# A change to a kernel

A Trainium2 kernel in Tile for eight cores. Each change is traced through the code before it is run; then its result is given, and at the end why.

## The reference

~~~python
import math
import jax, jax.numpy as jnp
from jax import lax
import numpy as np
D_MODEL = 1024
BATCH = 1
SEQ = 1024
DEPTH = 2
N_MIXERS = 2
N_META = 16
POOL_WINDOWS = (2, 4, 8, 16)
N_POOL_GROUPS = len(POOL_WINDOWS)
POOL_GC = D_MODEL // N_POOL_GROUPS
HEAD_DIM = 64
N_HEADS = D_MODEL // (2 * HEAD_DIM)
V_DIM = 2 * HEAD_DIM
Q_BLOCK = 128
N_BUCKETS = 32
MAX_DISTANCE = 128
D_FF = ((8 * D_MODEL + 3 * 256 - 1) // (3 * 256)) * 256
N_POOL_LAYERS = (DEPTH + 1) // 2
N_ATTN_LAYERS = DEPTH // 2
RMS_EPS = 1e-6
NEG_INF = -1e30
kernel_name = "hybrid_pool_diffattn_swiglu"
def rms_norm(x, g):
    xf = x.astype(jnp.float32)
    y = xf * lax.rsqrt(jnp.mean(xf * xf, axis=-1, keepdims=True) + RMS_EPS)
    return (y * g.astype(jnp.float32)).astype(x.dtype)
def pool_mixer(h, w_groups, scale):
    B, L, D = h.shape
    hf = h.astype(jnp.float32)
    c0 = jnp.concatenate([jnp.zeros((B, 1, D), jnp.float32), jnp.cumsum(hf, axis=1)], axis=1)
    t = jnp.arange(L)
    outs = []
    for g, w in enumerate(POOL_WINDOWS):
        sl = slice(g * POOL_GC, (g + 1) * POOL_GC)
        cg = c0[:, :, sl]
        lead = jnp.concatenate([jnp.zeros((B, w - 1, POOL_GC), jnp.float32), cg[:, : L + 1 - w]], axis=1)
        cnt = jnp.minimum(t + 1, w).astype(jnp.float32)[None, :, None]
        pooled = (cg[:, 1:] - lead) / cnt - hf[:, :, sl]
        outs.append(pooled.astype(h.dtype) @ w_groups[g])
    return jnp.concatenate(outs, axis=-1) * scale
def t5_causal_bucket(rel):
    n = jnp.maximum(rel, 0)
    max_exact = N_BUCKETS // 2
    nf = jnp.maximum(n, max_exact).astype(jnp.float32)
    large = max_exact + (jnp.log(nf / max_exact) / math.log(MAX_DISTANCE / max_exact)
                         * (N_BUCKETS - max_exact)).astype(jnp.int32)
    large = jnp.minimum(large, N_BUCKETS - 1)
    return jnp.where(n < max_exact, n, large)
def diff_attention(h, w_qkv, w_o, lq1, lk1, lq2, lk2, subln_g, rel_bias, lambda_init):
    B, L, D = h.shape
    Lp = ((L + Q_BLOCK - 1) // Q_BLOCK) * Q_BLOCK
    pad = ((0, 0), (0, Lp - L), (0, 0))
    qkv = h @ w_qkv
    q, k, v = jnp.split(qkv, 3, axis=-1)
    q = jnp.pad(q, pad).reshape(B, Lp, N_HEADS, 2, HEAD_DIM).transpose(0, 2, 3, 1, 4)
    k = jnp.pad(k, pad).reshape(B, Lp, N_HEADS, 2, HEAD_DIM).transpose(0, 2, 3, 1, 4)
    v = jnp.pad(v, pad).reshape(B, Lp, N_HEADS, V_DIM).transpose(0, 2, 1, 3).astype(jnp.float32)
    lam = (jnp.exp(jnp.sum(lq1.astype(jnp.float32) * lk1.astype(jnp.float32)))
           - jnp.exp(jnp.sum(lq2.astype(jnp.float32) * lk2.astype(jnp.float32))) + lambda_init)
    scale = 1.0 / math.sqrt(HEAD_DIM)
    kpos = jnp.arange(Lp)
    def block(i):
        q0 = i * Q_BLOCK
        qb = lax.dynamic_slice_in_dim(q, q0, Q_BLOCK, axis=3)
        rel = (q0 + jnp.arange(Q_BLOCK))[:, None] - kpos[None, :]
        bias = rel_bias[t5_causal_bucket(rel)].astype(jnp.float32).transpose(2, 0, 1)
        s = jnp.einsum('bhmqd,bhmkd->bhmqk', qb, k).astype(jnp.float32) * scale + bias[None, :, None]
        s = jnp.where(rel >= 0, s, NEG_INF)
        p = jax.nn.softmax(s, axis=-1)
        a = p[:, :, 0] - lam * p[:, :, 1]
        return jnp.einsum('bhqk,bhkv->bhqv', a, v)
    o = lax.map(block, jnp.arange(Lp // Q_BLOCK))
    o = o.transpose(1, 0, 3, 2, 4).reshape(B, Lp, N_HEADS, V_DIM)[:, :L]
    o = rms_norm(o, subln_g) * (1.0 - lambda_init)
    return o.reshape(B, L, D).astype(h.dtype) @ w_o
def swiglu(h, w_gate, w_up, w_down):
    return (jax.nn.silu(h @ w_gate) * (h @ w_up)) @ w_down
def setup_float32(seed: int = 0) -> dict:
    key = jax.random.key(0)
    ks = jax.random.split(key, 20)
    f32 = jnp.float32
    nrm = lambda k, s, sc: jax.random.normal(k, s, f32) * sc
    D, F = D_MODEL, D_FF
    return {
        "x": nrm(ks[0], (BATCH, SEQ, D), 1.0),
        "meta_tokens": nrm(ks[1], (N_META, D), 1.0),
        "rel_bias": nrm(ks[2], (N_BUCKETS, N_HEADS), 0.5),
        "mix_norm_g": 1.0 + nrm(ks[3], (DEPTH, D), 0.05),
        "ffn_norm_g": 1.0 + nrm(ks[4], (DEPTH, D), 0.05),
        "pool_w": nrm(ks[5], (N_POOL_LAYERS, N_POOL_GROUPS, POOL_GC, POOL_GC), POOL_GC ** -0.5),
        "pool_scale": 1.0 + nrm(ks[6], (N_POOL_LAYERS, D), 0.1),
        "attn_w_qkv": nrm(ks[7], (N_ATTN_LAYERS, D, 3 * D), D ** -0.5),
        "attn_w_o": nrm(ks[8], (N_ATTN_LAYERS, D, D), D ** -0.5),
        "lambda_q1": nrm(ks[9], (N_ATTN_LAYERS, HEAD_DIM), 0.1),
        "lambda_k1": nrm(ks[10], (N_ATTN_LAYERS, HEAD_DIM), 0.1),
        "lambda_q2": nrm(ks[11], (N_ATTN_LAYERS, HEAD_DIM), 0.1),
        "lambda_k2": nrm(ks[12], (N_ATTN_LAYERS, HEAD_DIM), 0.1),
        "subln_g": 1.0 + nrm(ks[13], (N_ATTN_LAYERS, V_DIM), 0.05),
        "ffn_w_gate": nrm(ks[14], (DEPTH, D, F), D ** -0.5),
        "ffn_w_up": nrm(ks[15], (DEPTH, D, F), D ** -0.5),
        "ffn_w_down": nrm(ks[16], (DEPTH, F, D), F ** -0.5),
        "final_norm_g": 1.0 + nrm(ks[17], (D,), 0.05),
    }
def reference_float32(x, meta_tokens, rel_bias, mix_norm_g, ffn_norm_g, pool_w, pool_scale,
              attn_w_qkv, attn_w_o, lambda_q1, lambda_k1, lambda_q2, lambda_k2, subln_g,
              ffn_w_gate, ffn_w_up, ffn_w_down, final_norm_g):
    B = x.shape[0]
    meta = jnp.broadcast_to(meta_tokens.astype(x.dtype)[None], (B, N_META, D_MODEL))
    h = jnp.concatenate([meta, x], axis=1)
    for i in range(DEPTH):
        hn = rms_norm(h, mix_norm_g[i])
        j = i // N_MIXERS
        if i % N_MIXERS == 0:
            h = h + pool_mixer(hn, pool_w[j], pool_scale[j])
        else:
            lambda_init = 0.8 - 0.6 * math.exp(-0.3 * i)
            h = h + diff_attention(hn, attn_w_qkv[j], attn_w_o[j], lambda_q1[j], lambda_k1[j],
                                   lambda_q2[j], lambda_k2[j], subln_g[j], rel_bias, lambda_init)
        h = h + swiglu(rms_norm(h, ffn_norm_g[i]), ffn_w_gate[i], ffn_w_up[i], ffn_w_down[i])
    h = rms_norm(h, final_norm_g)
    return h[:, N_META:]
_drawn_inputs = setup_float32
def setup_float32(seed=0):
    import zlib
    import numpy as np
    out = dict(_drawn_inputs(seed))
    spreads = {}
    factors = {}
    for name, (base, spread) in spreads.items():
        noise = np.random.default_rng([zlib.crc32(name.encode()), seed]).standard_normal(out[name].shape)
        drawn = base * np.exp(spread * noise) if base else spread * noise
        out[name] = __import__('jax').numpy.asarray(drawn.astype(out[name].dtype))
    for name, factor in factors.items():
        out[name] = (out[name] * factor).astype(out[name].dtype)
    return out
def setup_inputs():
    return {k: jnp.asarray(v).astype(jnp.bfloat16) for k, v in setup_float32(0).items()}
def reference(**inputs):
    out = reference_float32(**{k: v.astype(jnp.float32) for k, v in inputs.items()})
    return jax.tree.map(lambda v: v.astype(jnp.bfloat16), out)
~~~

## The kernel

This version passes the check below.

~~~python
import math
from contextlib import ExitStack
import ml_dtypes
import numpy as np
import concourse.bass as bass
from concourse import mybir
from concourse.libnrt import ArmIdentity
from concourse.replica_groups import get_dma_mask_from_physical
BF = mybir.dt.bfloat16
F32 = mybir.dt.float32
A = mybir.AluOpType
AF = mybir.ActivationFunctionType
X = mybir.AxisListType.X
POOL = mybir.EngineType.Pool
GROUP = [list(range(8))]
WINDOWS = (2, 4, 8, 16)
D, FH, KT = 1024, 1408, 8
NF = FH // 128
EPS = 1e-6
LN_EXP = "natural_log_exp_and_others"
LAMBDA_INIT = 0.8 - 0.6 * math.exp(-0.3)
def input_shard_spec():
    return {}
def _bf(a):
    return np.ascontiguousarray(a).astype(ml_dtypes.bfloat16)
def _band_main():
    m = np.zeros((128, 5, 128), np.float32)
    k = np.arange(128)[:, None]
    n = np.arange(128)[None, :]
    for w, win in enumerate(WINDOWS):
        d = n - k
        m[:, w, :] = np.where((d >= 0) & (d < win), 1.0 / win, 0.0) - (d == 0)
    m[:, 4, :] = np.eye(128)
    return _bf(m.reshape(128, 640))
def _band_halo():
    out = np.zeros((8, 48, 5, 260), np.float32)
    for r in range(8):
        for half, owner in ((0, r), (1, r ^ 1)):
            base = half * 130
            halo = {}
            if owner == 0:
                for j in range(16):
                    halo[j - 16] = 32 + j
            else:
                for j in range(16):
                    halo[j - 16] = half * 16 + j
            for w, win in enumerate(WINDOWS):
                for n in range(15):
                    for k in range(n - win + 1, 0):
                        out[r, halo[k], w, base + n] += 1.0 / win
                for c in range(2):
                    t = 2 * owner + c
                    cnt = min(t + 1, win)
                    for k in range(max(0, t - win + 1), t + 1):
                        out[r, 32 + k, w, base + 128 + c] += 1.0 / cnt
                    out[r, 32 + t, w, base + 128 + c] -= 1.0
            for c in range(2):
                out[r, 32 + 2 * owner + c, 4, base + 128 + c] = 1.0
    return _bf(out.reshape(8, 48, 1300))
def _bucket(rel):
    n = np.maximum(rel, 0)
    nf = np.maximum(n, 16).astype(np.float32)
    large = 16 + (np.log(nf / np.float32(16)) / np.float32(math.log(8.0)) * np.float32(16)).astype(np.int32)
    return np.where(n < 16, n, np.minimum(large, 31))
def _bias_onehot():
    m = np.zeros((33, 384), np.float32)
    for z in range(384):
        rel = 255 - z
        if rel < 0:
            m[32, z] = -1e30
        else:
            m[_bucket(np.array(rel)), z] += 1.0
            m[31, z] -= 1.0
    return _bf(m)
def _pieces(lo, hi):
    while lo < hi:
        e = min(hi, (lo // 512 + 1) * 512)
        yield lo, e
        lo = e
def kernel(tc, ins, outs):
    nc = tc.nc
    pa_of = {}
    for k in range(128):
        arm = ArmIdentity(k, n=128)
        pa_of[arm.logical] = arm.pa
    class Ordered:
        def __init__(self, eng):
            self._eng = eng
        def __getattr__(self, name):
            fn = getattr(self._eng, name)
            def call(*a, **k):
                return tc.keep_in_program_order(fn(*a, **k))
            return call
    VE, AC, GP, SP = Ordered(nc.vector), Ordered(nc.scalar), Ordered(nc.gpsimd), Ordered(nc.sync)
    def mm(*a, **k):
        return tc.keep_in_program_order(nc.tensor.matmul(*a, **k))
    def act_set(name):
        tc.keep_in_program_order(nc.scalar.preload_act_table_set(name))
    def touch(dst, src):
        GP.tensor_copy(dst, src)
    nc.scalar.preload_act_table_set(LN_EXP)
    pid = nc.sync.partition_id()
    half = pid % 2
    partner = (pid // 2) * 2 + (1 - half)
    band_d = nc.inline_tensor(_band_main(), name="band_main")
    halo_d = nc.inline_tensor(_band_halo(), name="band_halo")
    oh_d = nc.inline_tensor(_bias_onehot(), name="bias_onehot")
    anti_d = nc.inline_tensor(_bf(np.eye(128)[::-1]), name="anti_ident")
    x, meta = ins["x"], ins["meta_tokens"]
    wg, wu, wd = ins["ffn_w_gate"], ins["ffn_w_up"], ins["ffn_w_down"]
    es = ExitStack()
    const = es.enter_context(tc.sbuf_pool(name="const", bufs=1))
    wpool = es.enter_context(tc.sbuf_pool(name="wpool", bufs=1))
    shared = es.enter_context(tc.sbuf_pool(name="shared", bufs=1))
    dram = es.enter_context(tc.tile_pool(name="dramp", bufs=1, space=bass.MemoryType.DRAM))
    hall = shared.tile([128, KT, 1040], BF, name="hall")
    recv = shared.tile([128, KT, 130], BF, name="recv")
    rall = shared.tile([128, 1040], F32, name="rall")
    oall = shared.tile([128, 8, 128], BF, name="oall")
    p0 = tc.sbuf_pool(name="p0", bufs=1)
    P0 = p0.__enter__()
    xo = P0.tile([128, D], BF, name="xo")
    xp = P0.tile([128, D], BF, name="xp")
    xh = P0.tile([128, D], BF, name="xh")
    VE.memset(xh[:], 0.0)
    band = const.tile([128, 5, 128], BF, name="band")
    halo = P0.tile([128, 5, 260], BF, name="halo")
    VE.memset(halo[:], 0.0)
    gv = const.tile([41, 128], BF, name="gv")
    pw = P0.tile([128, 4, 2, 256], BF, name="pw")
    x2 = x[0]
    AC.dma_start(out=band[:].rearrange("p a b -> p (a b)"), in_=band_d[:, :])
    AC.dma_start(out=xh[32:48, :], in_=meta[:, :])
    SP.dma_start(out=xo[:], in_=x2[bass.ds(pid * 128, 128), :])
    SP.dma_start(out=xp[:], in_=x2[bass.ds(partner * 128, 128), :])
    SP.dma_start(out=xh[0:16, :], in_=x2[bass.ds((pid * 128 + 1008) % 1024, 16), :])
    SP.dma_start(out=xh[16:32, :], in_=x2[bass.ds((partner * 128 + 1008) % 1024, 16), :])
    SP.dma_start(out=halo[0:48, :, :].rearrange("p a b -> p (a b)"), in_=halo_d[bass.ds(pid, 1), :, :].rearrange("o p f -> (o p) f"))
    GP.dma_start(out=gv[0:16, :], in_=ins["mix_norm_g"].rearrange("l (a b) -> (l a) b", b=128))
    GP.dma_start(out=gv[16:32, :], in_=ins["ffn_norm_g"].rearrange("l (a b) -> (l a) b", b=128))
    GP.dma_start(out=gv[32:40, :], in_=ins["pool_scale"][0].rearrange("(a b) -> a b", b=128))
    GP.dma_start(out=gv[40:41, :], in_=ins["subln_g"][:, :])
    SP.dma_start(out=pw[:], in_=ins["pool_w"][0].rearrange("g (k p) c -> p g k c", p=128))
    ident = band[:, 4, :]
    def wtile(name, shape, tag):
        return wpool.tile(shape, BF, name=name, tag=tag)
    CH = ((0, 256), (256, 640), (640, 1024), (1024, 1408))
    g0 = wtile("g0", [128, KT, FH], "wA")
    u0 = wtile("u0", [128, KT, FH], "wB")
    for a, b in CH:
        for t, w in ((g0, wg), (u0, wu)):
            SP.dma_start(out=t[:, :, a:b], in_=w[0].rearrange("(k p) f -> p k f", p=128)[:, :, bass.ds(half * FH + a, b - a)])
    d0 = wtile("d0", [128, NF, D], "wC")
    wd0 = wd[0].rearrange("(k p) f -> p k f", p=128)
    for a, b in ((0, 6), (6, 11)):
        SP.dma_start(out=d0[:, a:b, :], in_=wd0[:, bass.ds(half * NF + a, b - a), :])
    wqo = wtile("wqo", [128, NF * D], "wF")
    wqkv = wqo[:, 0:3072].rearrange("p (k f) -> p k f", k=KT)
    wo = wqo[:, 3072:11264].rearrange("p (k f) -> p k f", k=8)
    for j in range(3):
        SP.dma_start(out=wqkv[:, :, 128 * j:128 * j + 128], in_=ins["attn_w_qkv"][0].rearrange("(k p) f -> p k f", p=128)[:, :, bass.ds(pid * 128 + 1024 * j, 128)])
    relb = const.tile([33, 1], BF, name="relb")
    VE.memset(relb[:], 1.0)
    SP.dma_start(out=relb[0:32, :], in_=ins["rel_bias"][:, bass.ds(pid, 1)])
    anti = const.tile([128, 128], BF, name="anti")
    SP.dma_start(out=anti[:], in_=anti_d[:, :])
    oh = const.tile([33, 384], BF, name="oh")
    SP.dma_start(out=oh[:], in_=oh_d[:, :])
    lam4 = const.tile([128, 4, 64], BF, name="lam4")
    for i, nme in enumerate(("lambda_q1", "lambda_k1", "lambda_q2", "lambda_k2")):
        SP.dma_start(out=lam4[:, i, :], in_=bass.AP(ins[nme], 0, [[0, 128], [1, 64]]))
    gfin = const.tile([128, D], BF, name="gfin")
    SP.dma_start(out=wo, in_=ins["attn_w_o"][0].rearrange("(k p) f -> p k f", p=128))
    ones = const.tile([128, 128], BF, name="ones")
    VE.memset(ones[:], 1.0)
    wz = const.tile([128, 512], BF, name="wz")
    VE.memset(wz[:], 0.0)
    ident2 = const.tile([128, 128], BF, name="ident2")
    epsc = const.tile([128, 1], F32, name="epsc")
    VE.memset(epsc[:], EPS)
    lnh = const.tile([128, 1], F32, name="lnh")
    VE.memset(lnh[:], math.log(0.5))
    gT = const.tile([128, 41], F32, name="gT")
    def fold(t):
        for w in (4, 2, 1):
            VE.tensor_tensor(t[:, 0:w, :], t[:, 0:w, :], t[:, w:2 * w, :], A.add)
    def rstd_of(out, ss, n, bias=0.0):
        AC.activation(out, ss, AF.Ln, scale=1.0 / n, bias=epsc[:])
        AC.activation(out, out, AF.Exp, scale=-0.5, bias=bias)
    h1 = const.tile([128, KT, 260], BF, name="h1")
    h2 = const.tile([128, KT, 130], BF, name="h2")
    neglam = const.tile([128, 1], F32, name="neglam")
    tb = const.tile([128, 256], BF, name="tb")
    gsub = const.tile([128, 1], F32, name="gsub")
    ps0 = tc.psum_pool(name="ps0", bufs=8)
    PS = ps0.__enter__()
    def bank(name="bk"):
        return PS.tile([128, 512], F32, name=name, tag="bk")
    pwm = bank("pwm")
    for i in range(7):
        mm(pwm[:], wz[:, 0:128], wz[:], start=True, stop=True, skip_group_check=True)
    ss = P0.tile([128, 3], F32, name="ss")
    junk = P0.tile([128, D], BF, name="junk")
    sq = const.tile([128, KT, 260], BF, name="sq")
    junk2 = sq[:].rearrange("p a b -> p (a b)")[:, 0:D]
    AC.activation(junk[:], xo[:], AF.Square, accum_out=ss[:, 0:1])
    VE.scalar_tensor_tensor(junk2, xp[:], 1.0, xp[:], A.mult, A.mult, accum_out=ss[:, 1:2])
    AC.activation(junk[:], xh[:], AF.Square, accum_out=ss[:, 2:3])
    rs = P0.tile([128, 3], F32, name="rs")
    rstd_of(rs[:], ss[:], D)
    scaled = {}
    for j, (nm, np_, bw, width) in enumerate((("o", 128, band, 128), ("p", 128, band, 128), ("h", 128, halo, 260))):
        sb = P0.tile([np_, 4, width], BF, name="sb" + nm)
        VE.tensor_scalar(sb[:], bw[:, 0:4, :], rs[0:np_, j:j + 1], None, A.mult)
        scaled[nm] = sb
    xT = P0.tile([128, KT, 260], BF, name="xT")
    pl = P0.tile([128, KT, 260], BF, name="pl")
    def mix(m, w, dst):
        c = slice(128 * m, 128 * m + 128)
        p = bank()
        mm(p[:, 0:128], xo[:, c], scaled["o"][:, w, :], start=True, stop=False, skip_group_check=True)
        mm(p[:, 130:258], xp[:, c], scaled["p"][:, w, :], start=False, stop=False, skip_group_check=True)
        mm(p[:, 0:260], xh[:, c], scaled["h"][:, w, :], start=False, stop=True, skip_group_check=True)
        if m % 2 == 0:
            VE.tensor_scalar(dst[:, m, :], p[:, 0:260], gT[:, m:m + 1], None, A.mult)
        else:
            AC.activation(dst[:, m, :], p[:, 0:260], AF.Copy, scale=gT[:, m:m + 1])
    banks = [bank() for _ in range(KT)]
    for src, c0 in ((xo, 0), (xp, 130)):
        for m in range(KT):
            mm(banks[m][:, c0:c0 + 128], src[:, 128 * m:128 * m + 128], ident, start=(c0 == 0), stop=False, skip_group_check=True)
    for m in range(KT):
        mm(banks[m][:, 0:260], xh[:, 128 * m:128 * m + 128], halo[:, 4, :], start=False, stop=True, skip_group_check=True)
        AC.activation(xT[:, m, :], banks[m][:, 0:260], AF.Copy)
    pt = PS.tile([128, 1024], BF, name="ptb", tag="bk")
    tc.keep_in_program_order(nc.tensor.transpose(pt[:, 0:41], gv[:, :], ident[0:41, 0:41]))
    VE.tensor_copy(gT[:], pt[:, 0:41])
    VE.tensor_scalar(gsub[:], gT[:, 40:41], 1.0 - LAMBDA_INIT, None, A.mult)
    VE.tensor_scalar(ident2[:], ident, 2.0, None, A.mult)
    ssq = bank("ssq")
    P1p = None
    hg = const.tile([128, KT, 260], BF, name="hg")
    def poolw(m):
        g, mm_ = m // 2, m % 2
        p = bank()
        for k in range(2):
            mm(p[:, 0:260], pw[:, g, k, 128 * mm_:128 * mm_ + 128], pl[:, 2 * g + k, :], start=(k == 0), stop=(k == 1))
        VE.scalar_tensor_tensor(h1[:, m, :], p[:, 0:260], gT[:, 32 + m:33 + m], xT[:, m, :], A.mult, A.add)
        AC.activation(hg[:, m, :], h1[:, m, :], AF.Copy, scale=gT[:, 16 + m:17 + m])
        GP.tensor_tensor(sq[:, m, :], h1[:, m, :], h1[:, m, :], A.mult)
    for g in range(4):
        mix(2 * g, g, pl)
        mix(2 * g + 1, g, pl)
        if g:
            poolw(2 * g - 2)
            poolw(2 * g - 1)
    poolw(6)
    poolw(7)
    p0.__exit__(None, None, None)
    P1p = tc.sbuf_pool(name="p1", bufs=1, reuse_waits="tile")
    P1 = P1p.__enter__()
    rst = P1.tile([128, 260], F32, name="rst")
    act = P1.tile([128, NF, 260], BF, name="act")
    for f in range(NF):
        pg, pu = bank("pg"), bank("pu")
        for t, p in ((g0, pg), (u0, pu)):
            for k in range(KT):
                mm(p[:, 0:260], t[:, k, 128 * f:128 * f + 128], hg[:, k, :], start=(k == 0), stop=(k == KT - 1))
            if f == 0 and t is u0:
                fold(sq)
                mm(ssq[:, 0:260], ones[:], sq[:, 0, :], start=True, stop=True)
                rstd_of(rst[:], ssq[:, 0:260], D)
                act_set("exp_and_others")
        gs = P1.tile([128, 260], F32, name="gs", bufs=2)
        us = P1.tile([128, 260], F32, name="us", bufs=2)
        VE.tensor_tensor(gs[:], pg[:, 0:260], rst[:], A.mult)
        VE.tensor_tensor(us[:], pu[:, 0:260], rst[:], A.mult)
        th = P1.tile([128, 260], F32, name="th", bufs=2)
        AC.activation(th[:], gs[:], AF.Tanh, scale=0.5)
        a1 = P1.tile([128, 260], F32, name="a1", bufs=2)
        VE.scalar_tensor_tensor(a1[:], th[:], 1.0, gs[:], A.add, A.mult)
        VE.tensor_tensor(act[:, f, :], a1[:], us[:], A.mult)
    bl = bank("bl")
    mm(bl[0:1, 0:384], relb[:], oh[:], start=True, stop=True)
    brow = const.tile([1, 384], BF, name="brow")
    VE.tensor_copy(brow[:], bl[0:1, 0:384])
    bdr = dram.tile([1, 384], BF, name="bdr")
    SP.dma_start(out=bdr[:], in_=brow[:])
    bap = bdr[:]
    SP.dma_start(out=tb[:], in_=bass.AP(bap.tensor, bap.offset, [[1, 128], [1, 256]]))
    lp = const.tile([128, 2, 64], F32, name="lp")
    VE.tensor_tensor(lp[:, 0, :], lam4[:, 0, :], lam4[:, 1, :], A.mult)
    VE.tensor_tensor(lp[:, 1, :], lam4[:, 2, :], lam4[:, 3, :], A.mult)
    ls = const.tile([128, 2], F32, name="ls")
    VE.tensor_reduce(ls[:], lp[:], X, A.add)
    AC.activation(ls[:], ls[:], AF.Exp)
    VE.tensor_tensor(neglam[:], ls[:, 1:2], ls[:, 0:1], A.subtract)
    VE.tensor_scalar(neglam[:], neglam[:], -LAMBDA_INIT, None, A.add)
    act_set(LN_EXP)
    part = P1.tile([128, KT, 130], BF, name="part")
    own = P1.tile([128, KT, 130], F32, name="own")
    sq2 = sq[:, :, 0:130]
    h2g = P1.tile([128, KT, 130], BF, name="h2g")
    rst2 = const.tile([128, 130], F32, name="rst2")
    PIECES = ((0, 2), (2, 4), (4, 6), (6, 7), (7, 8))
    NP = len(PIECES)
    with tc.collective(replica_groups=GROUP, shared_outs=[hall[:], recv[:], rall[:], oall[:]], sems=2 * NP + 6) as cc:
        def down(m):
            p = bank()
            for f in range(NF):
                mm(p[:, 0:260], d0[:, f, 128 * m:128 * m + 128], act[:, f, :], start=(f == 0), stop=(f == NF - 1))
            AC.activation(part[:, m, :], p[:, 130:260], AF.Copy, scale=0.5)
            VE.scalar_tensor_tensor(own[:, m, :], p[:, 0:130], 0.5, h1[:, m, 0:130], A.mult, A.add)
        def pair_send(js):
            for arm in tc.SwitchCoreId([POOL], n=128):
                pa = pa_of[arm.logical ^ 1]
                for j in js:
                    a, b = PIECES[j]
                    cc.remote_dma(recv[:, a:b, :], part[:, a:b, :], remote_sem=cc.sems[j], pid=pa.pnc, routing_id=pa.rid, dma_engine_mask=0xFFFF)
            for j in js:
                a, b = PIECES[j]
                cc.wait_inc(cc.sems[j], 16, acquire=[recv[:, a:b, :]])
        def residual(j):
            a, b = PIECES[j]
            VE.tensor_tensor(h2[:, a:b, :], own[:, a:b, :], recv[:, a:b, :], A.add)
            AC.activation(sq2[:, a:b, :], h2[:, a:b, :], AF.Square)
            for m in range(a, b):
                VE.tensor_scalar(h2g[:, m, :], h2[:, m, :], gT[:, 8 + m:9 + m], None, A.mult)
        def gather(j):
            a, b = PIECES[j]
            inc = cc.remote_dma_broadcast_einops(hall[:, a:b, :].rearrange("p k (r f) -> p k r f", r=8), h2g[:, a:b, :], remote_sem=cc.sems[NP + j], repeat="R p k f -> S p k R f")
            cc.wait_inc(cc.sems[NP + j], inc, acquire=[hall[:, a:b, :]])
        for m in range(4):
            down(m)
        pair_send((0, 1))
        down(4)
        residual(0)
        down(5)
        residual(1)
        gather(0)
        gather(1)
        down(6)
        down(7)
        pair_send((2, 3, 4))
        for j in (2, 3, 4):
            residual(j)
        for j in (2, 3, 4):
            gather(j)
        P1p.__exit__(None, None, None)
        ps0.__exit__(None, None, None)
        P2p = tc.sbuf_pool(name="p2", bufs=1, reuse_waits="tile")
        P2 = P2p.__enter__()
        qT = P2.tile([128, 1024], BF, name="qT")
        kT = P2.tile([128, 1040], BF, name="kT")
        v = P2.tile([128, 8, 128], BF, name="v")
        hm = P2.tile([128, KT, 16], BF, name="hm")
        vm = P2.tile([16, 128], BF, name="vm")
        rcol = P2.tile([128, 9], F32, name="rcol")
        prs = wtile("prs", [128, 6, 1152], "wC")
        for i in range(6):
            GP.memset(prs[:, i, :], 0.0)
        psq = tc.psum_pool(name="psq", bufs=1, reuse_waits="tile")
        PQ = psq.__enter__()
        pk = [PQ.tile([128, 512], F32, name=f"pk{i}") for i in range(2)]
        pq = [PQ.tile([128, 512], F32, name=f"pq{i}") for i in range(2)]
        pv = [PQ.tile([128, 4, 128], F32, name=f"pv{i}") for i in range(2)]
        pm = PQ.tile([128, 512], F32, name="pm")
        px = PQ.tile([128, 512], F32, name="px")
        ra = rall[:].rearrange("p (r f) -> p r f", r=8)
        def qkv(k):
            st, sp = k == 0, k == KT - 1
            ha = hall[:, k, :].rearrange("p (r f) -> p r f", r=8)
            for t, c in ((pk, 128), (pq, 0)):
                for i in (1, 0):
                    mm(t[i][:], wqkv[:, k, c:c + 128], ha[:, 4 * i:4 * i + 4, 0:128], start=st, stop=sp)
            for r in range(8):
                mm(pv[r // 4][:, r % 4, :], ha[:, r, 0:128], wqkv[:, k, 256:384], start=st and r % 4 == 0, stop=sp, skip_group_check=True)
        for k in range(3):
            qkv(k)
        fold(sq2)
        mm(px[:, 0:130], ones[:], sq2[:, 0, :], start=True, stop=True, skip_group_check=True)
        rstd_of(rst2[:], px[:, 0:130], D)
        inc = cc.remote_dma_broadcast_einops(ra, rst2[:], remote_sem=cc.sems[2 * NP], repeat="R p f -> S p R f")
        cc.wait_inc(cc.sems[2 * NP], inc, acquire=[rall[:]])
        VE.tensor_copy(hm[:].rearrange("p k (r f) -> p k r f", r=8), hall[:].rearrange("p k (r f) -> p k r f", r=8)[:, :, :, 128:130])
        rj = P2.tile([128, 128], F32, name="rj")
        for r in range(8):
            VE.scalar_tensor_tensor(rj[:], ra[:, r, 0:128], 1.0, ident, A.mult, A.mult, accum_out=rcol[:, r:r + 1])
        VE.scalar_tensor_tensor(rj[0:16, 0:16].rearrange("p (r f) -> p r f", r=8), ra[0:16, :, 128:130], 1.0, ident[0:16, 0:16].rearrange("p (r f) -> p r f", r=8), A.mult, A.mult, accum_out=rcol[0:16, 8:9])
        for k in range(3, KT - 1):
            qkv(k)
        for k in range(KT):
            mm(pm[:, 0:16], wqkv[:, k, 128:256], hm[:, k, :], start=(k == 0), stop=(k == KT - 1), skip_group_check=True)
        for k in range(KT):
            mm(pm[0:16, 128:256], hm[:, k, :], wqkv[:, k, 256:384], start=(k == 0), stop=(k == KT - 1), skip_group_check=True)
        qkv(KT - 1)
        AC.activation(vm[:], pm[0:16, 128:256], AF.Copy, scale=rcol[0:16, 8:9])
        v4 = dict(r=4)
        for src, dst, i, sc in ((pk, kT, 1, 1.0), (pk, kT, 0, 1.0), (pq, qT, 1, 0.125), (pq, qT, 0, 0.125)):
            rr = ra[:, 4 * i:4 * i + 4, 0:128]
            if src is pk and i == 1:
                VE.tensor_tensor(kT[:, 1024:1040].rearrange("p (r f) -> p r f", r=8), pm[:, 0:16].rearrange("p (r f) -> p r f", r=8), ra[:, :, 128:130], A.mult)
            VE.scalar_tensor_tensor(dst[:, 512 * i:512 * i + 512].rearrange("p (r f) -> p r f", **v4), src[i][:].rearrange("p (r f) -> p r f", **v4), sc, rr, A.mult, A.mult)
        for r in range(8):
            AC.activation(v[:, r, :], pv[r // 4][:, r % 4, :], AF.Copy, scale=rcol[:, r:r + 1])
        psq.__exit__(None, None, None)
        def wload(name, src, cols, tag, trig):
            t = wtile(name, [128, KT, FH], tag)
            vw = src[1].rearrange("(k p) f -> p k f", p=128)
            touch(t[0:1, 0, 0:1], trig)
            for a in (0, 352, 704, 1056):
                SP.dma_start(out=t[:, :, a:a + 352], in_=vw[:, :, cols + a:cols + a + 352])
            return t
        def wloadd(name, r0, tag, trig):
            t = wtile(name, [128, NF, D], tag)
            vw = wd[1].rearrange("(k p) f -> p k f", p=128)
            touch(t[0:1, 0, 0:1], trig)
            for a, b in ((0, 3), (3, 6), (6, 9), (9, 11)):
                SP.dma_start(out=t[:, a:b, :], in_=vw[:, r0 + a:r0 + b, :])
            return t
        trig = rall[0:1, 0:1]
        g1 = [wload("g1a", wg, 0, "wD", trig), None]
        u1 = [wload("u1a", wu, 0, "wE", trig), None]
        g1[1] = wload("g1b", wg, FH, "wA", trig)
        psa = tc.psum_pool(name="psa", bufs=1, reuse_waits="tile")
        PA = psa.__enter__()
        osend = P2.tile([128, 8, 128], BF, name="osend")
        sc, Pd, ats, pos = {}, {}, {}, {}
        def score(i, mp):
            n = 128 * (i + 1)
            rows = slice(64 * mp, 64 * mp + 64)
            s = PA.tile([128, 1024], F32, name="s", bufs=2)
            sm = s[:, n:n + 16] if i < 7 else None
            if i == 7:
                sx = PA.tile([128, 4, 128], F32, name="po", bufs=2)
                sm = sx[:, 0, 0:16]
            q = qT[rows, 128 * i:128 * i + 128]
            for a, b in _pieces(0, n if i == 7 else n + 16):
                e = min(b, n)
                if a < e:
                    mm(s[:, a:e], q, kT[rows, a:e], start=True, stop=False, skip_group_check=True)
                if b > n:
                    mm(sm, q, kT[rows, 1024:1040], start=(a == n), stop=False, skip_group_check=True)
            if i == 7:
                mm(sm, q, kT[rows, 1024:1040], start=True, stop=False, skip_group_check=True)
            lo = max(0, n - 256)
            for a, b in _pieces(lo, n):
                o = 256 - n
                mm(s[:, a:b], anti[:], tb[:, o + a:o + b], start=False, stop=True, skip_group_check=True)
            if i == 0:
                mm(sm, anti[:], tb[:, 112:128], start=False, stop=True, skip_group_check=True)
            nm = P2.tile([128, 1], F32, name="nm", bufs=4)
            if i == 7:
                nm2 = P2.tile([128, 1], F32, name="nm2", bufs=2)
                VE.tensor_reduce(nm2[:], sm, X, A.max, negate=True)
                VE.tensor_reduce(nm[:], s[:, 0:n], X, A.max, negate=True)
                VE.tensor_tensor(nm[:], nm[:], nm2[:], A.min)
            else:
                VE.tensor_reduce(nm[:], s[:, 0:n + 16], X, A.max, negate=True)
            sc[i, mp] = (s, sm, nm)
        def probs(i, mp):
            n = 128 * (i + 1)
            s, sm, nm = sc.pop((i, mp))
            pr = prs[:, (2 * i + mp) % 6, :]
            l = P2.tile([128, 1], F32, name="l", bufs=6)
            if i == 7:
                l2 = P2.tile([128, 1], F32, name="l2", bufs=2)
                AC.activation(pr[:, n:n + 16], sm, AF.Exp, bias=nm[:], accum_out=l2[:])
                AC.activation(pr[:, 0:n], s[:, 0:n], AF.Exp, bias=nm[:], accum_out=l[:])
                GP.tensor_tensor(l[:], l[:], l2[:], A.add)
            else:
                AC.activation(pr[:, 0:n + 16], s[:, 0:n + 16], AF.Exp, bias=nm[:], accum_out=l[:])
            Pd[i, mp] = (pr, l)
        def norm(i, mp):
            pr, l = Pd[i, mp]
            r = P2.tile([128, 1], F32, name="r", bufs=4)
            VE.reciprocal(r[:], l[:])
            d = P2.tile([128, 128], BF, name="d", bufs=6)
            if mp == 0:
                GP.tensor_scalar(d[:], ident, r[:], None, A.mult)
            else:
                GP.tensor_scalar(d[:], ident, r[:], neglam[:], A.mult, A.mult)
            Pd[i, mp] = (pr, d)
        def transpose(i, g):
            b0 = 4 * g
            w = min(4, i + 2 - b0)
            if w <= 0:
                return
            if g == 0:
                ats[i] = P2.tile([128, 9, 128], BF, name="at", bufs=3)
            at = ats[i]
            pt = PA.tile([128, 4, 128], F32, name="pt" if g < 2 else "po", bufs=2)
            for n in range(w):
                for mp in range(2):
                    pr, d = Pd[i, mp]
                    mm(pt[:, n, :], pr[:, 128 * (b0 + n):128 * (b0 + n) + 128], d[:], start=(mp == 0), stop=(mp == 1), skip_group_check=True)
            if g == 1 or i < 4:
                VE.tensor_copy(at[:, b0:b0 + w, :], pt[:, 0:w, :])
            else:
                AC.activation(at[:, b0:b0 + w, :], pt[:, 0:w, :], AF.Copy)
        def values(i):
            at = ats.pop(i)
            po, slot = pos[i], i % 4
            for j in range(i + 1):
                mm(po[:, slot, :], v[:, j, :], at[:, j, :], start=(j == 0), stop=False, skip_group_check=True)
            mm(po[:, slot, :], vm[:], at[0:16, i + 1, :], start=False, stop=True, skip_group_check=True)
        osqs = {}
        def square(lo, n):
            po, s0 = pos[lo], lo % 4
            osqs[lo] = osq = P2.tile([128, 4, 128], BF, name="osq", bufs=2)
            AC.activation(osq[:, 0:n, :], po[:, s0:s0 + n, :], AF.Square)
        def subln(lo, n):
            po, s0 = pos[lo], lo % 4
            osq = osqs[lo]
            pss = PA.tile([128, 4, 128], F32, name="pt", bufs=2)
            mm(pss[:, 0:n, :], ones[:], osq[:, 0:n, :], start=True, stop=True, skip_group_check=True)
            ors = P2.tile([128, 4, 128], F32, name="ors", bufs=1)
            rstd_of(ors[:, 0:n, :], pss[:, 0:n, :], 128)
            VE.scalar_tensor_tensor(osend[:, lo:lo + n, :], po[:, s0:s0 + n, :], gsub[:], ors[:, 0:n, :], A.mult, A.mult)
        def on(j, fn, *a):
            if 0 <= j <= 7:
                fn(j, *a)
        def warm(n):
            w = PA.tile([128, 4, 128], F32, name="pt", bufs=2)
            for _ in range(n):
                mm(w[:].rearrange("p a b -> p (a b)"), wz[:, 0:128], wz[:], start=True, stop=True, skip_group_check=True)
        def new_po(*tiles):
            t = PA.tile([128, 4, 128], F32, name="po", bufs=2)
            for i in tiles:
                pos[i] = t
        for i in range(7, -1, -1):
            score(i, 0)
            on(i + 1, norm, 1)
            on(i + 2, transpose, 0)
            probs(i, 0)
            on(i + 2, transpose, 1)
            on(i + 2, transpose, 2)
            score(i, 1)
            if i >= 6:
                warm(8 if i == 7 else 4)
            norm(i, 0)
            probs(i, 1)
            if i == 4:
                new_po(7, 6, 5, 4)
            if i == 0:
                new_po(3, 2, 1)
            on(i + 3, values)
            if i == 1:
                square(4, 4)
        norm(0, 1)
        transpose(1, 0)
        values(2)
        subln(4, 4)
        transpose(0, 0)
        values(1)
        square(1, 3)
        new_po(0)
        values(0)
        square(0, 1)
        subln(1, 3)
        subln(0, 1)
        warm(12)
        inc = cc.remote_dma_broadcast_einops(oall[:], osend[:], remote_sem=cc.sems[2 * NP + 1], rearrange="R p S f -> S p R f")
        cc.wait_inc(cc.sems[2 * NP + 1], inc, acquire=[oall[:]])
        psa.__exit__(None, None, None)
        P2p.__exit__(None, None, None)
        trig = oall[0:1, 0, 0:1]
        u1[1] = wload("u1b", wu, FH, "wB", trig)
        d1 = [wloadd("d1a", 0, "wC", trig), None]
        P3p = tc.sbuf_pool(name="p3", bufs=1, reuse_waits="tile")
        P3 = P3p.__enter__()
        touch(gfin[0:1, 0:1], trig)
        SP.dma_start(out=gfin[:], in_=bass.AP(ins["final_norm_g"], 0, [[0, 128], [1, D]]))
        ps3 = tc.psum_pool(name="ps3", bufs=1, reuse_waits="tile")
        PB = ps3.__enter__()
        h3 = P3.tile([128, KT, 128], BF, name="h3")
        h3g = P3.tile([128, KT, 128], BF, name="h3g")
        sq3 = P3.tile([128, KT, 128], BF, name="sq3")
        ss3 = PB.tile([128, 512], F32, name="ss3")
        for m in range(KT):
            p = PB.tile([128, 512], F32, name="pb", bufs=5)
            for h in range(8):
                mm(p[:, 0:128], wo[:, h, 128 * m:128 * m + 128], oall[:, h, :], start=(h == 0), stop=(h == 7))
            VE.tensor_tensor(h3[:, m, :], p[:, 0:128], h2[:, m, 0:128], A.add)
            VE.tensor_scalar(h3g[:, m, :], h3[:, m, :], gT[:, 24 + m:25 + m], None, A.mult)
            AC.activation(sq3[:, m, :], h3[:, m, :], AF.Square)
        d1[1] = wloadd("d1b", NF, "wF", trig)
        rs3 = P3.tile([128, 128], F32, name="rs3")
        act1 = P3.tile([128, 2 * NF, 128], BF, name="act1")
        rb = rs3[:].rearrange("p (o f) -> p o f", o=1)
        for f0 in range(0, 2 * NF, 4):
            nf = min(4, 2 * NF - f0)
            pg = PB.tile([128, 4, 128], F32, name="pb", bufs=5)
            pu = PB.tile([128, 4, 128], F32, name="pb", bufs=5)
            for ws, p in ((g1, pg), (u1, pu)):
                for q in range(nf):
                    f = f0 + q
                    t, ff = ws[f // NF], f % NF
                    for k in range(KT):
                        mm(p[:, q, :], t[:, k, 128 * ff:128 * ff + 128], h3g[:, k, :], start=(k == 0), stop=(k == KT - 1), skip_group_check=True)
                if f0 == 0 and ws is g1:
                    fold(sq3)
                    mm(ss3[:, 0:128], ones[:], sq3[:, 0, :], start=True, stop=True)
                    rstd_of(rs3[:], ss3[:, 0:128], D)
                    act_set("exp_and_others")
            rbb = rb.to_broadcast([128, nf, 128]) if hasattr(rb, "to_broadcast") else rb
            gs = P3.tile([128, 4, 128], F32, name="gs3", bufs=1)
            us = P3.tile([128, 4, 128], F32, name="us3", bufs=1)
            VE.tensor_tensor(gs[:, 0:nf, :], pg[:, 0:nf, :], rbb, A.mult)
            VE.tensor_tensor(us[:, 0:nf, :], pu[:, 0:nf, :], rbb, A.mult)
            th = P3.tile([128, 4, 128], F32, name="th3", bufs=1)
            AC.activation(th[:, 0:nf, :], gs[:, 0:nf, :], AF.Tanh, scale=0.5)
            VE.scalar_tensor_tensor(th[:, 0:nf, :], th[:, 0:nf, :], 1.0, gs[:, 0:nf, :], A.add, A.mult)
            VE.tensor_tensor(act1[:, f0:f0 + nf, :], th[:, 0:nf, :], us[:, 0:nf, :], A.mult)
        act_set(LN_EXP)
        COLS = ((0, 512), (512, 256), (768, 256))
        fs = P3.tile([128, 3], F32, name="fs")
        jk = P3.tile([128, 512], BF, name="jk")
        ys = P3.tile([128, D], BF, name="ys")
        ft = P3.tile([128, 1], F32, name="ft")
        for n, (c0, w) in enumerate(COLS):
            py = PB.tile([128, 512], F32, name="py", bufs=2)
            for m in range(w // 128):
                mm(py[:, 128 * m:128 * m + 128], h3[:, c0 // 128 + m, :], ident2[:], start=(m == 0), stop=False, skip_group_check=True)
            for f in range(2 * NF):
                mm(py[:, 0:w], act1[:, f, :], d1[f // NF][:, f % NF, c0:c0 + w], start=False, stop=(f == 2 * NF - 1), skip_group_check=True)
            AC.activation(jk[:, 0:w], py[:, 0:w], AF.Square, accum_out=fs[:, n:n + 1])
            if n < 2:
                VE.tensor_tensor(ys[:, c0:c0 + w], py[:, 0:w], gfin[:, c0:c0 + w], A.mult)
        VE.tensor_reduce(ft[:], fs[:], X, A.add)
        rstd_of(ft[:], ft[:], 4 * D, bias=lnh[:])
        VE.scalar_tensor_tensor(ys[:, 768:1024], py[:, 0:256], ft[:], gfin[:, 768:1024], A.mult, A.mult)
        fin = cc.sems[2 * NP + 2:2 * NP + 6]
        for arm in tc.SwitchCoreId([POOL], n=128):
            r = arm.logical % 8
            pa = pa_of[arm.logical - r]
            for n, (dst, src) in enumerate(((hall[:, r, 0:512], ys[:, 0:512]), (hall[:, r, 512:768], ys[:, 512:768]), (rall[:, r:r + 1], ft[:]), (hall[:, r, 768:1024], ys[:, 768:1024]))):
                cc.remote_dma(dst, src, remote_sem=fin[n], pid=pa.pnc, routing_id=pa.rid, dma_engine_mask=get_dma_mask_from_physical(arm.pa.phys, pa.phys))
            if r == 0:
                arrivals = sum(get_dma_mask_from_physical(pa_of[arm.logical + q].phys, pa.phys).bit_count() for q in range(8))
                for n, dst in enumerate((hall[:, :, 0:512], hall[:, :, 512:768], rall[:, 0:8], hall[:, :, 768:1024])):
                    cc.wait_inc(fin[n], arrivals, acquire=[dst])
        ov = outs[0][0].rearrange("(r p) f -> p r f", p=128)
        for r in range(8):
            if r % 4 != 3:
                VE.tensor_scalar(hall[:, r, 0:768], hall[:, r, 0:768], rall[:, r:r + 1], None, A.mult)
            else:
                AC.activation(hall[:, r, 0:768], hall[:, r, 0:768], AF.Copy, scale=rall[:, r:r + 1])
            if r % 2 == 1:
                SP.dma_start(out=ov[:, r - 1:r + 1, 0:768], in_=hall[:, r - 1:r + 1, 0:768])
        SP.dma_start(out=ov[:, :, 768:1024], in_=hall[:, :, 768:1024])
    ps3.__exit__(None, None, None)
    P3p.__exit__(None, None, None)
    es.close()
~~~

## The check

Each version is built for the chip and then run in the instruction-level simulator with its race detector on. The run must end, and the outputs must be finite and agree with the reference within bounds. A version can fail by a data race, a semaphore race, a deadlock, NaN or inf, wrong values, a read of memory that it has not written, or a refusal by the build. The simulator fills memory that was never written with NaN and refuses most reads of bytes that still belong to an earlier tile. Tile gives a tile its slot at its first write; tiles of one tag take their slots in the order in which the code first writes them, while other ready work may be reordered; a deadlock over slots is found when the kernel is built.

## Change 1, to the kernel above

~~~diff
--- before.py
+++ after.py
@@ -261,16 +261,7 @@
     P1 = P1p.__enter__()
     rst = P1.tile([128, 260], F32, name="rst")
     act = P1.tile([128, NF, 260], BF, name="act")
-    for f in range(NF):
-        pg, pu = bank("pg"), bank("pu")
-        for t, p in ((g0, pg), (u0, pu)):
-            for k in range(KT):
-                mm(p[:, 0:260], t[:, k, 128 * f:128 * f + 128], hg[:, k, :], start=(k == 0), stop=(k == KT - 1))
-            if f == 0 and t is u0:
-                fold(sq)
-                mm(ssq[:, 0:260], ones[:], sq[:, 0, :], start=True, stop=True)
-                rstd_of(rst[:], ssq[:, 0:260], D)
-                act_set("exp_and_others")
+    def gated(f, pg, pu):
         gs = P1.tile([128, 260], F32, name="gs", bufs=2)
         us = P1.tile([128, 260], F32, name="us", bufs=2)
         VE.tensor_tensor(gs[:], pg[:, 0:260], rst[:], A.mult)
@@ -280,6 +271,21 @@
         a1 = P1.tile([128, 260], F32, name="a1", bufs=2)
         VE.scalar_tensor_tensor(a1[:], th[:], 1.0, gs[:], A.add, A.mult)
         VE.tensor_tensor(act[:, f, :], a1[:], us[:], A.mult)
+    prev = None
+    for f in range(NF):
+        pg, pu = bank("pg"), bank("pu")
+        for t, p in ((g0, pg), (u0, pu)):
+            for k in range(KT):
+                mm(p[:, 0:260], t[:, k, 128 * f:128 * f + 128], hg[:, k, :], start=(k == 0), stop=(k == KT - 1))
+            if f == 1 and t is g0:
+                fold(sq)
+                mm(ssq[:, 0:260], ones[:], sq[:, 0, :], start=True, stop=True)
+                rstd_of(rst[:], ssq[:, 0:260], D)
+                act_set("exp_and_others")
+        if f:
+            gated(f - 1, *prev)
+        prev = (pg, pu)
+    gated(NF - 1, *prev)
     bl = bank("bl")
     mm(bl[0:1, 0:384], relb[:], oh[:], start=True, stop=True)
     brow = const.tile([1, 384], BF, name="brow")
@@ -509,17 +515,18 @@
             po, s0 = pos[lo], lo % 4
             osqs[lo] = osq = P2.tile([128, 4, 128], BF, name="osq", bufs=2)
             AC.activation(osq[:, 0:n, :], po[:, s0:s0 + n, :], AF.Square)
-        def subln(lo, n):
-            po, s0 = pos[lo], lo % 4
-            osq = osqs[lo]
+        def rms_sum(*parts):
             pss = PA.tile([128, 4, 128], F32, name="pt", bufs=2)
-            mm(pss[:, 0:n, :], ones[:], osq[:, 0:n, :], start=True, stop=True, skip_group_check=True)
-            ors = P2.tile([128, 4, 128], F32, name="ors", bufs=1)
-            rstd_of(ors[:, 0:n, :], pss[:, 0:n, :], 128)
-            VE.scalar_tensor_tensor(osend[:, lo:lo + n, :], po[:, s0:s0 + n, :], gsub[:], ors[:, 0:n, :], A.mult, A.mult)
-        def on(j, fn, *a):
-            if 0 <= j <= 7:
-                fn(j, *a)
+            for lo, n in parts:
+                s0 = lo % 4
+                mm(pss[:, s0:s0 + n, :], ones[:], osqs[lo][:, 0:n, :], start=True, stop=True, skip_group_check=True)
+            ors = P2.tile([128, 4, 128], F32, name="ors", bufs=2)
+            rstd_of(ors[:], pss[:], 128)
+            return ors
+        def scale_out(ors, *parts):
+            for lo, n in reversed(parts):
+                s0 = lo % 4
+                VE.scalar_tensor_tensor(osend[:, lo:lo + n, :], pos[lo][:, s0:s0 + n, :], gsub[:], ors[:, s0:s0 + n, :], A.mult, A.mult)
         def warm(n):
             w = PA.tile([128, 4, 128], F32, name="pt", bufs=2)
             for _ in range(n):
@@ -528,38 +535,42 @@
             t = PA.tile([128, 4, 128], F32, name="po", bufs=2)
             for i in tiles:
                 pos[i] = t
-        for i in range(7, -1, -1):
+        seq = (4, 7, 6, 5, 3, 2, 1, 0)
+        def at_(j, fn, *a):
+            if j >= 0:
+                fn(seq[j], *a)
+        for j, i in enumerate(seq):
             score(i, 0)
-            on(i + 1, norm, 1)
-            on(i + 2, transpose, 0)
+            at_(j - 1, norm, 1)
+            at_(j - 2, transpose, 0)
             probs(i, 0)
-            on(i + 2, transpose, 1)
-            on(i + 2, transpose, 2)
             score(i, 1)
-            if i >= 6:
-                warm(8 if i == 7 else 4)
             norm(i, 0)
+            if j < 2:
+                warm((3, 6)[j])
             probs(i, 1)
-            if i == 4:
+            at_(j - 2, transpose, 1)
+            at_(j - 2, transpose, 2)
+            if j == 3:
                 new_po(7, 6, 5, 4)
-            if i == 0:
+            if j == 7:
                 new_po(3, 2, 1)
-            on(i + 3, values)
-            if i == 1:
+            at_(j - 3, values)
+            if j == 6:
                 square(4, 4)
         norm(0, 1)
         transpose(1, 0)
         values(2)
-        subln(4, 4)
+        p44 = rms_sum((4, 4))
         transpose(0, 0)
         values(1)
         square(1, 3)
-        new_po(0)
+        pos[0] = PA.tile([128, 4, 128], F32, name="pt", bufs=2)
         values(0)
         square(0, 1)
-        subln(1, 3)
-        subln(0, 1)
-        warm(12)
+        scale_out(p44, (4, 4))
+        scale_out(rms_sum((0, 1), (1, 3)), (0, 1), (1, 3))
+        warm(10)
         inc = cc.remote_dma_broadcast_einops(oall[:], osend[:], remote_sem=cc.sems[2 * NP + 1], rearrange="R p S f -> S p R f")
         cc.wait_inc(cc.sems[2 * NP + 1], inc, acquire=[oall[:]])
         psa.__exit__(None, None, None)
@@ -617,6 +628,7 @@
         fs = P3.tile([128, 3], F32, name="fs")
         jk = P3.tile([128, 512], BF, name="jk")
         ys = P3.tile([128, D], BF, name="ys")
+        yo = P3.tile([128, D], BF, name="yo")
         ft = P3.tile([128, 1], F32, name="ft")
         for n, (c0, w) in enumerate(COLS):
             py = PB.tile([128, 512], F32, name="py", bufs=2)
@@ -641,14 +653,19 @@
                 for n, dst in enumerate((hall[:, :, 0:512], hall[:, :, 512:768], rall[:, 0:8], hall[:, :, 768:1024])):
                     cc.wait_inc(fin[n], arrivals, acquire=[dst])
         ov = outs[0][0].rearrange("(r p) f -> p r f", p=128)
-        for r in range(8):
-            if r % 4 != 3:
+        VE.tensor_scalar(yo[:, 512:768], ys[:, 512:768], ft[:], None, A.mult)
+        AC.activation(yo[:, 0:512], ys[:, 0:512], AF.Copy, scale=ft[:])
+        GP.tensor_copy(yo[:, 768:1024], ys[:, 768:1024])
+        SP.dma_start(out=ov[:, 0, :], in_=yo[:])
+        for r in range(1, 8):
+            if r % 3:
                 VE.tensor_scalar(hall[:, r, 0:768], hall[:, r, 0:768], rall[:, r:r + 1], None, A.mult)
             else:
                 AC.activation(hall[:, r, 0:768], hall[:, r, 0:768], AF.Copy, scale=rall[:, r:r + 1])
-            if r % 2 == 1:
-                SP.dma_start(out=ov[:, r - 1:r + 1, 0:768], in_=hall[:, r - 1:r + 1, 0:768])
-        SP.dma_start(out=ov[:, :, 768:1024], in_=hall[:, :, 768:1024])
+            if r in (1, 3, 5, 7):
+                a = max(r - 1, 1)
+                SP.dma_start(out=ov[:, a:r + 1, 0:768], in_=hall[:, a:r + 1, 0:768])
+        SP.dma_start(out=ov[:, 1:8, 768:1024], in_=hall[:, 1:8, 768:1024])
     ps3.__exit__(None, None, None)
     P3p.__exit__(None, None, None)
     es.close()
~~~

### Trace

1. The hunks, in order.
 - FFN 0: the gating becomes `gated(f, pg, pu)`, run one trip late; the `ssq` sum moves to `f == 1`, after `g0`. Tags: `bk` (8 banks), `gs`, `us`, `th`, `a1`.
 - `subln` becomes `rms_sum` and `scale_out`; `ors` gets two slots; tags `pt`, `osq`.
 - Attention order: `seq = (4, 7, 6, 5, 3, 2, 1, 0)`. Transposes of groups 1 and 2 move behind `probs(i, 1)`; `warm` counts change; `pos[0]` takes tag `pt`.
 - Output: new `yo` [128, 1024] BF; rows of r = 0 come from `yo`, and the `hall` loop runs over 1..7.

2. FFN 0. On trip 0 PE writes pg0 and pu0. On trip 1 it writes pg1, then `ssq`, then pu1, and `gated(0)` follows. Five of eight banks are live, since `pwm` and the pool-phase banks have been read out or have no reader left. Does `gated(0)` read `rst` before it is written? `rstd_of(rst[:], ...)` is written in trip 1 ahead of `gated(f - 1, *prev)`, so it does not. Ln and Exp precede `act_set("exp_and_others")`, and the first Tanh follows it. At trip 10 `gated(9)` runs, then `gated(NF - 1)`, so all 11 slices of `act` exist before `down`. This hunk closes.

3. Space. `wpool` holds six tags of 22528 B, 135168. `shared` is 16640 + 2080 + 4160 + 2048 = 24928. `const` with padding is about 23936. Together 184032. The Trainium skill's SBUF page leaves about 208 KiB, so about 28800 remain. P2: qT 2048, kT 2080, v 2048, hm 256, vm 256, rcol 64, rj 512, osend 2048, at 6912, d 1536, osq 2048, ors 4096, small ones 576, in all 24480. P3 with `yo`: 2048 x 5 (h3, h3g, sq3, ys, yo) + 512 + 5632 + 6144 + 1024 + 64 = 23616. Both fit. PSUM: s takes 2 x 2 banks, pt 2, po 2, eight in all.

4. PSUM slots of the new order. Tag `po` is first written in the order sx(7,0), sx(7,1) at j = 1, the group-2 transpose of tile 7 at j = 3, then (7,6,5,4) by `values(4)` later in j = 3, then (3,2,1) by `values(3)` at j = 7. Is a slot free for the last? The transpose's slot is freed by its copy into `at`, so yes. Tag `pt` at the end: transpose(1), the sum for (4,4), transpose(0), `pos[0]`, the second sum, warm. `pos[0]` holds one slot to the end, and the other is freed by the Ln that reads the second sum. No cycle appears.

5. Buffers of three and six. `at`: at trip j the tile of j-2 is written while that of j-3 waits for `values`; two of three are live. `d`: (j-2) both, (j-1) both and (j,0) make five of six. `osq` has three users over two slots; the first is read by `rms_sum((4, 4))` before `square(0, 1)` needs a slot. `square(4, 4)` at j = 6 follows `values` of 4, 7, 6 and 5 at j = 3..6. These hold.

6. `rms_sum((0, 1), (1, 3))` writes `pss[:, 0:1]` and `pss[:, 1:4]`, so the Ln over all four reads written data. Does the second `start=True` spoil the first sum? The Trainium skill's PSUM page says such a matmul clears bits over the bank, not data, and neither sum accumulates further. It closes.

7. The probability buffers. `probs` writes `pr = prs[:, (2 * i + mp) % 6, :]`, which is not a rotating pool but a fixed index computed from i. Descending order reuses a pair every three trips. With the new `seq`: tile 4 takes (8, 9) % 6 = 2, 3; tile 7 takes (14, 15) % 6 = 2, 3; tile 6 takes 0, 1; tile 5 takes 4, 5; tile 3 takes 0, 1; tile 2 takes 4, 5; tile 1 takes 2, 3; tile 0 takes 0, 1. Tiles 4 and 7 are neighbours in `seq`. Is tile 4 transposed before tile 7 writes?

8. Trip by trip. At j = 0 `probs(4, 0)` and `probs(4, 1)` fill slices 2 and 3, columns 0..655. At j = 1 `at_(j - 2, transpose, 0)` has j - 2 = -1 and does nothing; `probs(7, 0)` and `probs(7, 1)` then write columns 0..1039 of the same slices. At j = 2 `transpose(4, 0)` runs `mm(pt[:, n, :], pr[...], d[:], ...)` with `pr` from `Pd[4, mp]`, slices 2 and 3. The bytes there are tile 7's exponentials. No earlier read of tile 4's exists, so they are lost.

9. Could this be a race or an unwritten read instead? `prs` is one tile, memset and written through tracked accesses, and the write by tile 7 precedes the read in the code, so the ordering is sound and the bytes are initialised. The `d` of tile 4 holds 1/l of tile 4, nonzero and finite; tile 7's exponentials are at most about 1. The results are finite, but they are another tile's attention weights.

10. A second overlap of the same kind. At j = 4 `probs(3, 0)` and `probs(3, 1)` write columns 0..527 of slices 0 and 1, and `transpose(6, 1)`, now behind them, reads columns 512..1023 of tile 6 there. Sixteen columns are replaced. Tile 5 at j = 5 escapes: `probs(2, *)` reaches only column 399, below 512.

11. Size of the error. For tile 4, query rows 512..639 on every head use the weights of rows 896..1023, with columns 640..655 used as meta columns although they hold ordinary keys. `rms_sum` and `scale_out` normalise the output, so the magnitude stays ordinary while the direction is wrong. That feeds `wo` and the residual of one eighth of the rows, well beyond rounding.

12. Output hunk. `yo` is filled by VE (512..767), ACT (0..511) and Pool (768..1023, already scaled), all from SBUF, before `SP.dma_start(out=ov[:, 0, :], in_=yo[:])`. `ys` and `ft` are only read there, beside remote sends that also read them. The groups 1, 2:4, 4:6, 6:8 cover rows 1..7. It closes.

13. Weighing. Nothing found makes the build refuse or stall, and accesses stay ordered. The overwrite of slices 2 and 3 by tile 7 happens on every schedule, and tile 6's sixteen columns add to it. The forecast is finite but wrong outputs.

Verdict before the run: it gives wrong values (chance of passing: 4 in 100).

### Result

The version gave wrong values.

~~~text
AssertionError: relative error 2.090590e-01 > 2e-2
assert 0.2090589738246212 < 0.02
~~~

## Trying a fix

Steps 7 and 8 found it, with a second overlap in step 10: the relative error 2.090590e-01 against 2e-2 comes from `prs` slices chosen by `i`, so tile 7 replaces tile 4's weights before their transpose. The slice must follow the position in `seq`.

~~~diff
--- before.py
+++ after.py
@@ -468,5 +468,5 @@
             n = 128 * (i + 1)
             s, sm, nm = sc.pop((i, mp))
-            pr = prs[:, (2 * i + mp) % 6, :]
+            pr = prs[:, (2 * seq.index(i) + mp) % 6, :]
             l = P2.tile([128, 1], F32, name="l", bufs=6)
             if i == 7:
~~~

At trip j the probabilities now take the pair last used at trip j - 3, whose transposes all ended in trip j - 1. Three live pairs fill six slices, so the late group 1 and 2 transposes are safe too. No space, slot or semaphore count changes. Stale columns past the sixteen meta columns stay finite and reach only rows of `at` that `values` does not read. A further value fault hidden behind this one is the remaining risk. Chance of passing: 93 in 100.

The patched version passed the check.

The run confirms the cure: the check passes with the slice taken from the position in `seq`, and nothing of the new order or the late transposes is given up. The patched version was not run on a chip. The edit mends both overlaps at once, so no run shows how the error divided between tile 4 and tile 6. Reordering `seq` alone would have changed what the change set out to do.

## Why change 1 failed

The deciding rule comes from the code: a hand-rotated index is right only for visiting orders in which an item's last read of a slice comes before the next sharer overwrites the bytes it reads. A tile's transposes finish two trips after its `probs`, so sharers of a slice at least three trips apart are safe; nearer ones are safe only where the late write misses the columns still to be read. Before the change, `range(7, -1, -1)` put sharers three apart. A chip running the failing version's ordered instructions would compute the same wrong weights.

The trace in hindsight. Steps 7 and 8 decided it, and they hold: two neighbours in `seq` shared one pair of slices. Step 10 found a second overlap, which the patched version does not have either: by position, tile 6 takes slices 4 and 5 and tile 3 takes 2 and 3. Step 9 is inexact on one point: `norm` puts 1/l into `d` only for `mp == 0`, and for `mp == 1` it also multiplies by `neglam[:]`; the outputs are finite all the same.

The failure was a comparison error, which agrees with step 9's finding that the accesses stay ordered, initialised and finite. The patched version keeps the FFN, `po`, `rms_sum` and output changes and passes, so in the simulator the conclusions of steps 2 to 6 and 12 are borne out together, though no run tested one of those hunks alone.

To carry over. When a change reorders a loop, look for buffers indexed by hand from the loop's item number, as in `(2 * i + mp) % 6`, and recount in the new order how many trips separate two items that share a slice against how late the last read comes.
